# A change to a kernel

A Trainium2 kernel in Tile. Each change is traced through the code before it is run; then its result is given, and at the end why.

## The inputs

From the reference program:

~~~python
D_MODEL = 2048
BATCH = 1
SEQ = 128
DEPTH = 1
DEC_BATCH = 1
DEC_SEQ = 256
PAST_LEN = 128
GRID_W = 64
HEAD_DIM = 128
W_A = D_MODEL // 4
W_B = D_MODEL // 4
W_C = D_MODEL // 4
W_D = D_MODEL // 4
N_HEADS_A = W_A // HEAD_DIM
N_HEADS_B = W_B // HEAD_DIM
N_GROUPS_D = 4
GROUP_D = W_D // N_GROUPS_D
POOL_WINDOWS = (2, 4, 8, 16)
CHUNK_A = 64
CHUNK_B = 128
CONV_W = 3
D_FF = 5632
EPS = 1e-6
SPLIT_SIZES = (W_A,) * 5 + (W_B,) * 2 + (W_C,) * 3 + (W_D,)
D_IN = sum(SPLIT_SIZES)
SPLIT_POINTS = [int(v) for v in np.cumsum(SPLIT_SIZES)[:-1]]
kernel_name = 'hymba_style_diffusion_hgrn2_sgu_conv_pool_step'
_first_inputs = setup_inputs
_narrow_inputs = setup_inputs
~~~

The reference program's inputs, by name, type and shape:

~~~text
x_prompt: float32 [1, 128, 2048]
x_sample: float32 [1, 256, 2048]
c: float32 [1, 2048]
state_hgrn: float32 [1, 1, 2, 4, 128, 128]
c_ctx: float32 [2048]
w_ada: float32 [1, 2048, 12288]
b_ada: float32 [1, 12288]
norm_mix: float32 [1, 2048]
norm_ffn: float32 [1, 2048]
w_in: float32 [1, 2048, 5632]
lb_logits: float32 [1, 2, 512]
hgrn_norm: float32 [1, 512]
sgu_norm: float32 [1, 512]
w_sgu: float32 [1, 4, 128, 128]
b_sgu: float32 [1, 4, 128]
w_conv_c: float32 [1, 3, 512]
w_pool: float32 [1, 4, 128, 128]
pool_scale: float32 [1, 512]
w_out: float32 [1, 2048, 2048]
w_up: float32 [1, 2048, 11264]
w_conv_ffn: float32 [1, 3, 11264]
w_down: float32 [1, 5632, 2048]
norm_final: float32 [2048]
~~~

## The kernel

This version passes the check below.

~~~python
import numpy as np
import concourse.bass as bass
import concourse.tile as tile
from concourse import mybir
from concourse._compat import with_exitstack
F32 = mybir.dt.float32
F32R = mybir.dt.float32r
U8 = mybir.dt.uint8
AF = mybir.ActivationFunctionType
ALU = mybir.AluOpType
PSUM = bass.MemoryType.PSUM
P = 128
D = 2048
KD = D // P
T = 384
TP = 128
TS = 256
NG = 3
D_FF = 5632
GRID_W = 64
EPS = 1e-6
RANGES = ((0, TP, 0), (TP, T, 1))
WINDOWS = (2, 4, 8, 16)
LEVELS = (1, 2, 4, 8, 16, 32, 64)
PAD = 8
PW = PAD + TP + 2 * PAD + TS + PAD
OFF = (PAD, PAD + TP + 2 * PAD)
W_V, W_GBV, W_U, W_DX, W_CC, W_CH, W_CB, W_H0 = range(8)
N_WIN = 11
DUOS = ((W_V, W_GBV), (W_U, W_DX))
ROUNDS = ((0, 2), (2, 6), (6, 16))
ADA_PE = ((3, (0, 1)), (4, (0,)))
ADA_LAST = (4, (1,))
ADA_HELD = 8
ADA_DVE = ((2, (0, 1, 2, 3)), (5, (0, 1, 2, 3)))
START = ((), ((1,), (2,)), ((3, 4), (5, 6), (7,)))
WARM = (6, 8)
START_DVE = (3,)
RATE2 = 1.1
PARTS = ((0, 16), (16, 14), (30, 14))
SMALLS = (
    ("c", 32), ("norm_mix", 16), ("norm_ffn", 16), ("norm_final", 16), ("b_ada", 96),
    ("hgrn_norm", 4), ("sgu_norm", 4), ("pool_scale", 4), ("lb", 8),
    ("wcc", 12), ("wcf", 264),
)
T_DMA = 1.46
TABLES = (AF.Silu, AF.Sigmoid, AF.Gelu_apprx_tanh, AF.Exp, AF.Sqrt)
T_MM = 0.165
T_MM512 = 0.218
class Engine:
    def __init__(self, eng, pipe, key, fixed, slow, fast, quick):
        self._e, self._p, self._k = eng, pipe, key
        self._f, self._s, self._q, self._quick = fixed, slow, fast, quick
    table = None
    def __getattr__(self, name):
        f = getattr(self._e, name)
        if name == "dma_start":
            return f
        rate = self._q if name in self._quick else self._s
        def call(*args, **kw):
            out = kw["out"] if "out" in kw else args[0]
            n = 1
            for d in out.shape[1:]:
                n *= d
            cost = self._f + rate * n
            if name == "activation":
                cost += 0.09 * any(not isinstance(kw.get(x, 0.0), float) for x in ("scale", "bias"))
                func = kw.get("func", args[2])
                if func in TABLES and func != self.table:
                    self.table, cost = func, cost + 1.28
            self._p.book(self._k, cost)
            return f(*args, **kw)
        return call
class Pipe:
    def __init__(self, nc, pools, look_dma, look_split, backlog):
        self.nc = nc
        self.V = Engine(nc.vector, self, "d", 0.075, 1.04e-3, 0.52e-3, ("tensor_copy", "tensor_scalar"))
        self.S = Engine(nc.scalar, self, "a", 0.1, 0.83e-3, 0.83e-3, ())
        self.pools = pools
        self.LD, self.LS = look_dma, look_split
        self.backlog = backlog
        self.chunks = []
        self.threads = []
        self.now = 0.0
        self.clock = {"d": 0.0, "a": 0.0, "q": 12.0}
        self.end = 0.0
    def add(self, **chunk):
        self.chunks.append(dict(chunk, n=len(self.chunks)))
    def book(self, key, cost):
        self.clock[key] = max(self.clock[key], self.now) + cost
        self.end = max(self.end, self.clock[key])
    def dma(self, c):
        raw = self.pools[self.home(c)].tile([P, 1024], F32, tag="raw", name="raw")
        self.nc.sync.dma_start(raw, c["src"])
        c["raw"] = raw
        self.clock["q"] = max(self.clock["q"], self.now) + T_DMA
        c["there"] = self.clock["q"] + 2.0
    until = 0
    def home(self, c):
        if c.get("spare") is not None:
            return "spare"
        if "home" not in c:
            c["home"] = "pairs" if self.turn % 9 % 2 and c["n"] < self.until else "raw"
            self.turn += 1
        return c["home"]
    turn = 0
    def split(self, c):
        if not c.get("split", True):
            return 0
        def gen():
            c["hi"] = self.pools["hi"].tile([P, 1024], F32R, tag="hi", name="whi")
            c["lo"] = self.pools["lo"].tile([P, 1024], F32R, tag="lo", name="wlo")
            self.S.copy(c["hi"], c["raw"])
            yield
            self.V.tensor_sub(c["lo"], c["raw"], c["hi"].bitcast(F32))
        c["gen"] = gen()
        self.threads.insert(sum(t[0] in self.splits for t in self.threads), [c["gen"], c["there"]])
        self.splits.append(c["gen"])
        return 1
    splits = []
    hold = True
    def spawn(self, gen, delay=0.0):
        self.threads.append([gen, self.clock[delay] + 0.1 if isinstance(delay, str) else self.now + delay])
    def start(self, gen):
        self.spawn(gen)
        self.step(self.threads[-1])
    def step(self, th):
        self.end = self.now
        try:
            wait = next(th[0])
        except StopIteration:
            self.threads.remove(th)
            if th[0] in self.splits:
                self.splits.remove(th[0])
            return False
        th[1] = self.clock[wait] + 0.1 if isinstance(wait, str) else max(self.end, self.now) + (wait or 0.1)
        return True
    def run_threads(self):
        for th in list(self.threads):
            own = th[0] in self.splits
            if own and self.hold:
                continue
            while th in self.threads and th[1] <= self.now and (own or max(self.clock["d"], self.clock["a"]) - self.now < self.backlog):
                self.step(th)
    def finish(self, gen=None):
        while True:
            left = [th for th in self.threads if gen is None or th[0] is gen]
            if not left:
                return
            for th in left:
                while self.step(th):
                    pass
    def run(self):
        n = len(self.chunks)
        nxt, ahead, loaded = 0, 0, 0
        for c in sorted((c for c in self.chunks if "early" in c), key=lambda c: c["early"]):
            self.dma(c)
        for i in range(-1, n):
            while loaded < n:
                if "early" in self.chunks[loaded]:
                    loaded += 1
                    continue
                first = self.chunks[loaded].get("spare")
                if first is not None and i < first:
                    break
                if first is None:
                    home = self.home(self.chunks[loaded])
                    if sum(c.get("home") == home for c in self.chunks[i + 1:loaded]) >= self.LD[home]:
                        break
                self.dma(self.chunks[loaded])
                loaded += 1
            while nxt < loaded and ahead < self.LS + (i >= 0):
                ahead += self.split(self.chunks[nxt])
                nxt += 1
            if i < 0:
                continue
            c = self.chunks[i]
            ahead -= c.get("split", True)
            if c.get("pre"):
                c["pre"]()
            if self.now < c["there"]:
                self.now = c["there"]
                self.run_threads()
            if c.get("gen"):
                self.finish(c["gen"])
            for cost in c["mm"](c):
                self.now += cost
                self.run_threads()
            self.chunks[i] = c = {"spare": c.get("spare"), "home": c.get("home")}
@with_exitstack
def trunk(ctx, tc, a, o):
    nc = tc.nc
    const = ctx.enter_context(tc.tile_pool(name="const", bufs=1))
    wp = ctx.enter_context(tc.tile_pool(name="wp", bufs=1))
    sp = ctx.enter_context(tc.tile_pool(name="sp", bufs=20))
    hp = ctx.enter_context(tc.tile_pool(name="hp", bufs=1))
    tmp = ctx.enter_context(tc.tile_pool(name="tmp", bufs=2))
    psa = ctx.enter_context(tc.tile_pool(name="psa", bufs=5, space=PSUM))
    psm = ctx.enter_context(tc.tile_pool(name="psm", bufs=3, space=PSUM))
    class WPool:
        def __init__(self, bufs):
            self.bufs = bufs
        def tile(self, *args, **kw):
            return wp.tile(*args, bufs=self.bufs, **kw)
    class Spare:
        def tile(self, shape, dtype, tag, name):
            return sp.tile(shape, dtype, tag="s", name=name)
    class Pairs:
        def tile(self, shape, dtype, tag, name):
            return big(name)
    pipe = Pipe(nc, {"spare": Spare(), "pairs": Pairs(), "raw": WPool(5), "hi": WPool(3), "lo": WPool(3)}, {"raw": 5, "pairs": 4}, 2, 2.5)
    V, S, G, PE, SY = pipe.V, pipe.S, nc.gpsimd, nc.tensor, nc.sync
    def slot(name, dtype=F32, shape=(P, 4, T)):
        return sp.tile(list(shape), dtype, tag="s", name=name)
    def row_tile(name):
        return tmp.tile([P, T], F32, name=name, tag="t", bufs=3)
    def wide(name):
        return hp.tile([P, 512], F32, name=name, tag="v2", bufs=4)
    def pair(name):
        return big(name)[:, 0:2 * T].rearrange("p (i t) -> p i t", i=2)
    def big(name):
        return hp.tile([P, 1024], F32, name=name, tag="kq", bufs=4)
    def acc(name):
        return psa.tile([P, 512], F32, tag="acc", name=name)
    def misc(name):
        return psm.tile([P, 512], F32, tag="m", name=name)
    def pe(cost, out, *args, **kw):
        PE.matmul(out, *args, **kw)
        pipe.now += cost
    n_small = sum(n for _, n in SMALLS)
    x = [slot(f"x{i}") for i in range(4)]
    sm = const.tile([P, n_small], F32, name="sm")
    posr = const.tile([P, 32], F32, name="posr")
    pos = wide("pos")
    misc_c = const.tile([P, 2 * P], F32, name="misc_c")
    def load_x(i, t, q):
        q.dma_start(t, a["xT"][i * 512:(i + 1) * 512].rearrange("(k p) t -> p k t", p=P))
    load_x(0, x[0], SY)
    SY.dma_start(posr, a["pos_r"].rearrange("p k c -> p (k c)"))
    SY.dma_start(sm, a["smalls"])
    S.dma_start(misc_c, a["misc"])
    load_x(1, x[1], SY)
    S.dma_start(pos, a["pos_c"].rearrange("p k c -> p (k c)"))
    load_x(2, x[2], SY)
    load_x(3, x[3], SY)
    ident = misc_c[:, 0:P]
    ones = misc_c[:, P:2 * P]
    one1 = misc_c[:, P:P + 1]
    at, off = {}, 0
    for name, n in SMALLS:
        at[name] = sm[:, off:off + n]
        off += n
    cvec = at["c"].rearrange("p (k v) -> p k v", v=2)
    b_ada = at["b_ada"].rearrange("p (i k) -> p i k", k=KD)
    wcc = at["wcc"].rearrange("p (m w) -> p m w", w=3)
    wcf = at["wcf"].rearrange("p (m w) -> p m w", w=3)
    eps = const.tile([P, 1], F32, name="eps")
    G.memset(eps, EPS)
    warm = const.tile([P, 1], F32, name="warm")
    mhalf = const.tile([P, 4], F32, name="mhalf")
    G.memset(mhalf, -0.5)
    masks = const.tile([P, 8, P], U8, name="masks")
    mix = {}
    sqacc = const.tile([P, T], F32, name="sqacc")
    mods = const.tile([P, 6, KD, 2], F32, name="mods")
    def late_constants():
        lower_bounds()
        for i in range(2):
            m = wide("mload")
            G.dma_start(m, a["masks"][:, 512 * i:512 * (i + 1)])
            V.tensor_copy(masks[:, 4 * i:4 * i + 4].rearrange("p l t -> p (l t)"), m)
    def mixer_weights():
        t = slot("mixw", shape=(P, 12, P))
        mix["wsT"], mix["wpl"], mix["bsg"] = t[:, 0:4], t[:, 4:8], t[:, 8:12]
        G.dma_start(mix["wsT"], a["w_sguT"].rearrange("h s p -> s h p"))
        G.dma_start(mix["wpl"], a["w_pool"].rearrange("g i o -> i g o"))
        G.dma_start(mix["bsg"], a["b_sgu"].rearrange("(o n) -> o n", o=1).to_broadcast([P, 512]).rearrange("q (h p) -> q h p", h=4))
    def mixer_state():
        mix["st0"] = slot("st0", shape=(P, 8, P))
        G.dma_start(mix["st0"], a["state"].rearrange("d h k v -> k (d h) v"))
    lb8 = at["lb"]
    lbt = const.tile([P, 4, 8], F32, name="lbt")
    lb, omlb = lbt[:, 0], lbt[:, 1]
    def lower_bounds():
        V.tensor_max(lbt[:, 0], lb8, lb8)
        V.tensor_sub(lbt[:, 1], lb8, lbt[:, 0])
        S.activation(lbt[:, 2], lbt[:, 1], AF.Exp)
        V.reciprocal(lbt[:, 3], lbt[:, 2])
        V.tensor_mul(lbt[:, 2], lbt[:, 2], lbt[:, 3])
        V.tensor_sub(lb, lbt[:, 2], lbt[:, 2])
        V.tensor_scalar(out=omlb, in0=lb, scalar1=-1.0, scalar2=1.0, op0=ALU.mult, op1=ALU.add)
    pick = const.tile([P, 64], F32, name="pick")
    G.memset(pick, 0.0)
    G.memset(pick[:, 31:32], 1.0)
    svp = const.tile([P, 64], F32, name="svp")
    V.memset(svp, 0.0)
    sv = svp[:, 0:2 * KD].rearrange("p (k v) -> p k v", v=2)
    S.activation(sv, cvec, AF.Silu)
    S.activation(warm, eps, AF.Sqrt)
    def mean_square_rows(ps, sq):
        for g in range(NG):
            pe(0.21, ps[:, g:g + 1], sq[:, g * P:(g + 1) * P], one1, start=True, stop=True)
    def rstd_of(ps, n, count, name):
        r = tmp.tile([P, n], F32, name=f"{name}_r")
        V.tensor_scalar(out=r, in0=ps[:, 0:n], scalar1=1.0 / count, scalar2=EPS, op0=ALU.mult, op1=ALU.add)
        q = tmp.tile([P, n], F32, name=f"{name}_q")
        G.tensor_tensor(out=q, in0=r, in1=mhalf[:, 0:n], op=ALU.pow)
        return q
    def diags(q):
        out = []
        for g in range(NG):
            dg = tmp.tile([P, P], F32, name="dg", bufs=3)
            V.tensor_scalar(out=dg, in0=ident, scalar1=q[:, g:g + 1], scalar2=None, op0=ALU.mult)
            out.append(dg)
        return out
    def broadcast_rows(dst, dgs):
        for g in range(NG):
            pe(0.22, dst[:, g * P:(g + 1) * P], ones, dgs[g], start=True, stop=True)
    bc1 = tmp.tile([P, T], F32, name="bc1", bufs=1)
    def add_pos(xt, i, pos, posr):
        lat = xt[:, :, TP:T].rearrange("p k (r c) -> p k r c", c=GRID_W)
        if i < 2:
            add = posr[:, 16 * i:16 * i + 16].rearrange("p (k c) -> p k c", c=4).unsqueeze(3).to_broadcast([P, 4, 4, GRID_W])
        else:
            add = pos[:, 256 * (i - 2):256 * (i - 1)].rearrange("p (k c) -> p k c", c=GRID_W).unsqueeze(2).to_broadcast([P, 4, 4, GRID_W])
        for k in range(4):
            V.tensor_add(lat[:, k], lat[:, k], add[:, k])
    n1 = {}
    def input_squares(i):
        add_pos(x[i], i, pos, posr)
        n1[i] = slot("sq0")
        for k in range(0, 4, 2):
            S.activation(n1[i][:, k:k + 2], x[i][:, k:k + 2], AF.Square)
    def keep_warm(n):
        ps = misc("ps_warm")
        for _ in range(n):
            PE.matmul(ps[:, 0:2 * P], ident, misc_c, start=True, stop=True)
    def input_pairs(i):
        V.tensor_add(n1[i][:, 0:2], n1[i][:, 0:2], n1[i][:, 2:4])
    def input_sums(i):
        if i == 0:
            n1["ps"] = misc("ps_n1")
        for k in range(2):
            PE.matmul(n1["ps"][:, 0:T], ones, n1[i][:, k], start=i == 0 and k == 0, stop=i == 3 and k == 1)
    def input_norm():
        v1 = row_tile("v1")
        S.activation(v1, n1["ps"][:, 0:T], AF.Sqrt, bias=eps, scale=1.0 / D)
        V.reciprocal(bc1, v1)
    def columns(ps, n, place):
        tr = tmp.tile([P, 8, 32], F32, name="tr")
        V.transpose(tr[:, 0:n].rearrange("p j c -> p (j c)"), ps[:, 0:32 * n])
        j0 = 0
        for i, k0, m in place:
            dst = mods[:, i, k0:k0 + m]
            V.tensor_add(dst, tr[:, j0:j0 + m, 0:2], b_ada[:, i, k0:k0 + m].unsqueeze(2).to_broadcast([P, m, 2]))
            if i in (1, 4):
                nm = at["norm_mix" if i == 1 else "norm_ffn"][:, k0:k0 + m]
                V.scalar_tensor_tensor(out=dst, in0=dst, scalar=1.0, in1=nm.unsqueeze(2).to_broadcast([P, m, 2]), op0=ALU.add, op1=ALU.mult)
            j0 += m
    ada_ps = {}
    def ada_pe(src, key, k0, nk, place, then=None):
        w = 256 // nk
        def mm(c):
            if k0 == 0:
                ada_ps[key] = misc("ps_ada")
            ps = ada_ps[key]
            raw = c["raw"].rearrange("p (k s n) -> p k s n", k=nk, s=4)
            for k in range(k0, k0 + nk):
                for s in range(4):
                    PE.matmul(ps[32 * s:32 * s + 32, 0:w], svp[:, 2 * k:2 * k + 32], raw[:, k - k0, s], start=k == 0, stop=k == KD - 1, tile_position=(0, 32 * s))
                yield 0.07 + w * 0.00167
            if k0 + nk == KD:
                def later():
                    columns(ada_ps.pop(key), w // 32, place)
                    yield
                    if then:
                        then()
                pipe.spawn(later(), 0.2)
        return dict(src=src, mm=mm, split=False)
    def ada_mod_pe(i, halves=(0, 1)):
        return [ada_pe(a["w_ada_pe"][i - 2, h, k], (i, h), k, 1, [(i, 8 * h, 8)]) for h in halves for k in range(KD)]
    ada_acc, pending, ada_done = {}, [], {}
    def ada_dve(src, key, k2, place, then=None):
        def mm(c):
            raw = c["raw"].rearrange("p (k n) -> p k n", k=2)
            if k2 == 0:
                while len(pending) > 1:
                    pipe.finish(pending.pop(0))
                ada_acc[key] = [wide("aacc0"), wide("aacc1")]
            t = ada_acc[key]
            for kk in range(2):
                k = 2 * k2 + kk
                for v in range(2):
                    if k == 0:
                        V.tensor_scalar(out=t[v], in0=raw[:, kk], scalar1=sv[:, k, v:v + 1], scalar2=None, op0=ALU.mult)
                    else:
                        V.scalar_tensor_tensor(out=t[v], in0=raw[:, kk], scalar=sv[:, k, v:v + 1], in1=t[v], op0=ALU.mult, op1=ALU.add)
            if k2 == 7:
                def later():
                    ps = misc("ps_mod")
                    for v in range(2):
                        for s in range(4):
                            PE.matmul(ps[32 * s:32 * s + 32, 0:P], pick[:, 31 - v:63 - v], t[v][:, s * P:(s + 1) * P], start=v == 0, stop=v == 1, tile_position=(0, 32 * s))
                    pipe.now += 0.56
                    yield 0.4
                    columns(ps, 4, place)
                    yield
                    if then:
                        then()
                pending.append(later())
                ada_done[key] = pending[-1]
                pipe.spawn(pending[-1], "d")
            yield 0.0
        return dict(src=src, mm=mm, split=False)
    def ada_mod_dve(i, q4s):
        return [ada_dve(a["w_ada_dve"][i - 2, q4, k2], (i, q4), k2, [(i, 4 * q4, 4)]) for q4 in q4s for k2 in range(8)]
    def mm_a(out, wh, wl, xh, xl, first, last):
        PE.matmul(out, wh, xh, start=first, stop=False)
        PE.matmul(out, wh, xl, start=False, stop=False)
        PE.matmul(out, wl, xh, start=False, stop=last)
    def mm_b(out, xh, xl, wh, wl, first, last):
        PE.matmul(out, xh, wh, start=first, stop=False)
        PE.matmul(out, xh, wl, start=False, stop=False)
        PE.matmul(out, xl, wh, start=False, stop=last)
    def split_affine(src, hi, lo, A, B, bc):
        t = row_tile("ht")
        V.tensor_mul(t, src, bc)
        yield
        for t0, t1, v in RANGES:
            S.activation(t[:, t0:t1], t[:, t0:t1], AF.Identity, scale=A[:, v:v + 1], bias=B[:, v:v + 1])
        S.copy(hi, t)
        yield
        V.tensor_sub(lo, t, hi.bitcast(F32))
    hh, hl = [None] * 4, [None] * 4
    def h_slots(i, name):
        hh[i] = slot(f"{name}h{i}", F32R)
        hl[i] = slot(f"{name}l{i}", F32R)
    h_done, h_queue, h_workers = set(), [], []
    def h_worker():
        while h_queue:
            yield from h_make(h_queue.pop(0))
        h_workers.pop()
    def h_make(j):
        if j % 4 == 0:
            h_slots(j // 4, "h")
        parts = split_affine(x[j // 4][:, j % 4], hh[j // 4][:, j % 4], hl[j // 4][:, j % 4], mods[:, 1, j], mods[:, 0, j], bc1)
        if j == 0:
            yield next(parts)
            pipe.hold = False
            pipe.finish(pipe.splits[0])
        yield from parts
        h_done.add(j)
    z = {}
    yh, yl = [None] * 4, [None] * 4
    def y_slots(i):
        yh[i] = slot(f"yh{i}", F32R)
        yl[i] = slot(f"yl{i}", F32R)
    def need_h(n):
        while not all(k in h_done for k in range(n)):
            for th in list(pipe.threads):
                if th in pipe.threads and th[0] not in pipe.splits:
                    pipe.step(th)
    def win_shape(grp):
        return (NG, 512) if grp in (W_V, W_GBV) else (4, T)
    def win_product(grp, out, m, k, hi, lo, first, last):
        w = slice(m * P, (m + 1) * P)
        xh, xl = hh[k // 4][:, k % 4], hl[k // 4][:, k % 4]
        if grp in (W_V, W_GBV):
            mm_b(out, xh[:, w], xl[:, w], hi, lo, first, last)
            return 3 * T_MM512
        mm_a(out[:, 0:T], hi[:, w], lo[:, w], xh, xl, first, last)
        return 3 * T_MM
    def win_duo(i, k):
        def mm(c):
            need_h(k + 1)
            for n, grp in enumerate(DUOS[i]):
                n_acc, width = win_shape(grp)
                if k == 0:
                    z[grp] = slot(f"z{grp}", shape=(P, n_acc, width))
                for m in range(n_acc):
                    t = acc("acc0")
                    s = slice(512 * n, 512 * n + 512)
                    yield win_product(grp, t, m, k, c["hi"][:, s], c["lo"][:, s], True, True)
                    (ev_add if k else ev_first)(z[grp], m, t[:, 0:width])
        return dict(src=a["w_in_1"][i, k], mm=mm)
    def win_group(grp, rnd, evac):
        k_lo, k_hi = ROUNDS[rnd]
        n_acc, width = win_shape(grp)
        accs = []
        out = []
        for k0 in range(k_lo, k_hi, 2):
            def pre(k0=k0):
                if rnd < 2 or grp == 0:
                    need_h(k0 + 2)
                if rnd == 2 and k0 == k_lo:
                    if grp == 0:
                        mixer_weights()
                    if grp == W_CC:
                        late_constants()
                    if grp == W_H0:
                        mixer_state()
            def mm(c, k0=k0):
                if k0 == k_lo:
                    accs.extend(acc(f"acc{m}") for m in range(n_acc))
                    if rnd == 0:
                        z[grp] = slot(f"z{grp}", shape=(P, n_acc, width))
                hi = c["hi"].rearrange("p (k n) -> p k n", k=2)
                lo = c["lo"].rearrange("p (k n) -> p k n", k=2)
                for m in range(n_acc):
                    for kk in range(2):
                        yield win_product(grp, accs[m], m, k0 + kk, hi[:, kk], lo[:, kk], k0 + kk == k_lo, k0 + kk == k_hi - 1)
                    if k0 + 2 == k_hi:
                        evac(z[grp], m, accs[m][:, 0:width])
            out.append(dict(src=a["w_in"][grp, k0 // 2], mm=mm, pre=pre))
        return out
    def ev_first(zt, m, t):
        S.copy(zt[:, m], t)
    def ev_add(zt, m, t):
        V.tensor_add(zt[:, m], t, zt[:, m])
    def ev_gbv(zt, m, t):
        ev_add(zt, m, t)
        if m == NG - 1:
            pipe.spawn(sgu_norm(zt), "d")
    def sgu_norm(zt):
        ms = tmp.tile([P, 4], F32, name="ms")
        for g in range(NG):
            S.activation(zt[:, g], zt[:, g], AF.Gelu_apprx_tanh)
            yield False
        for g in range(NG):
            S.activation(wide("junk"), zt[:, g], AF.Square, accum_out=ms[:, g:g + 1])
            yield False
        yield "a"
        q = rstd_of(ms, NG, 512, "sg")
        yield 0.9
        for g in range(NG):
            S.activation(zt[:, g], zt[:, g], AF.Copy, scale=q[:, g:g + 1])
            yield False
    def ev_u(zt, m, t):
        ev_add(zt, m, t)
        if m == 3:
            pipe.spawn(sgu(zt), "d")
    def sgu(u):
        for h in range(4):
            S.activation(u[:, h], u[:, h], AF.Gelu_apprx_tanh)
            yield False
        gb = z.pop(W_GBV)
        for h in range(4):
            ps = misc("ps_sgu")
            for g in range(NG):
                pe(0.22, ps[:, g * P:(g + 1) * P], gb[:, g, h * P:(h + 1) * P], mix["wsT"][:, h], start=True, stop=True)
            yield
            t = row_tile("sgt").rearrange("p (g t) -> p g t", g=NG)
            V.scalar_tensor_tensor(out=t, in0=ps[:, 0:T].rearrange("p (g t) -> p g t", g=NG), scalar=at["sgu_norm"][:, h:h + 1],
                                   in1=mix["bsg"][:, h].unsqueeze(1).to_broadcast([P, NG, P]), op0=ALU.mult, op1=ALU.add)
            V.tensor_mul(u[:, h], t.rearrange("p g t -> p (g t)"), u[:, h])
            yield
    def ev_dx(zt, m, t):
        ev_add(zt, m, t)
        if m == 3:
            pipe.spawn(pool(z.pop(W_DX)), "d")
    def pool(d):
        inv = slot("inv")
        G.dma_start(inv.rearrange("p m t -> p (m t)"), a["invcnt"].rearrange("(o n) -> o n", o=1).to_broadcast([P, 4 * T]))
        yield 3.0
        y_slots(3)
        for m in range(4):
            w = WINDOWS[m]
            pad = wide("padx")
            G.memset(pad[:, 0:PW], 0.0)
            for (t0, t1, v) in RANGES:
                S.copy(pad[:, OFF[v]:OFF[v] + t1 - t0], d[:, m, t0:t1])
            yield
            cur, nxt, step = pad, wide("pads"), 1
            while step < w:
                n = PW - 2 * step + 1
                V.tensor_add(nxt[:, 0:n], cur[:, 0:n], cur[:, step:step + n])
                cur, nxt, step = nxt, cur, 2 * step
                yield
            for (t0, t1, v) in RANGES:
                s0 = OFF[v] - w // 2
                V.tensor_mul(nxt[:, t0:t1], cur[:, s0:s0 + t1 - t0], inv[:, m, t0:t1])
            V.tensor_sub(d[:, m], nxt[:, 0:T], d[:, m])
            yield
            ps = misc("ps_pool")
            pe(0.65, ps[:, 0:T], mix["wpl"][:, m], d[:, m], start=True, stop=True)
            sc = at["pool_scale"][:, m:m + 1]
            S.activation(yh[3][:, m], ps[:, 0:T], AF.Identity, scale=sc)
            yield
            V.scalar_tensor_tensor(out=yl[3][:, m], in0=ps[:, 0:T], scalar=sc, in1=yh[3][:, m].bitcast(F32), op0=ALU.mult, op1=ALU.subtract)
            yield
    def conv3(dst, src, w, m):
        for (t0, t1, v) in RANGES:
            V.scalar_tensor_tensor(out=dst[:, t0 + 1:t1], in0=src[:, t0:t1 - 1], scalar=w[:, m, 0:1], in1=dst[:, t0 + 1:t1], op0=ALU.mult, op1=ALU.add)
            V.scalar_tensor_tensor(out=dst[:, t0:t1 - 1], in0=src[:, t0 + 1:t1], scalar=w[:, m, 2:3], in1=dst[:, t0:t1 - 1], op0=ALU.mult, op1=ALU.add)
    def ev_ch(zt, m, t):
        ev_add(zt, m, t)
        V.tensor_mul(z[W_CC][:, m], z[W_CC][:, m], zt[:, m])
        S.activation(zt[:, m], z[W_CC][:, m], AF.Copy, scale=wcc[:, m, 1:2])
        if m == 3:
            pipe.spawn(conv(z[W_CC], zt), "a")
    def conv(cc, yc):
        for m in range(4):
            conv3(yc[:, m], cc[:, m], wcc, m)
            yield
        z.pop(W_CC)
    def ev_cb(zt, m, t):
        ev_add(zt, m, t)
        if m == 3:
            def mul():
                yc = z[W_CH]
                for m in range(4):
                    V.tensor_mul(yc[:, m], yc[:, m], zt[:, m])
                    yield
                z.pop(W_CB)
            pipe.spawn(mul(), "d")
    def ev_head(zt, m, t, hd):
        ev_add(zt, m, t)
        if m == 3:
            pipe.spawn(hgrn(zt, hd), "d")
    so = o["state"]
    def hgrn(zt, hd):
        z.pop(W_H0 + hd)
        vt, st0 = z[W_V], mix["st0"]
        Q, F, B = zt[:, 0], zt[:, 1], zt[:, 2]
        for d, y in enumerate((F, B)):
            S.activation(y, y, AF.Sigmoid)
        yield False
        for d, y in enumerate((F, B)):
            c = 4 * d + hd
            S.activation(y, y, AF.Identity, scale=omlb[:, c:c + 1], bias=lb[:, c:c + 1])
        S.activation(zt[:, 3], zt[:, 3], AF.Silu)
        yield
        wk = slot("hw")
        Vf, Vb, Uf, Ub = wk[:, 0], wk[:, 1], wk[:, 2], wk[:, 3]
        kq = pair("kq")
        KM, QM = kq[:, 0], kq[:, 1]
        S.activation(Vf, F, AF.Copy, scale=-1.0, bias=1.0)
        S.activation(Vb, B, AF.Copy, scale=-1.0, bias=1.0)
        V.tensor_mul(Uf, Q, F)
        V.tensor_mul(Ub, Q, B)
        yield
        V.tensor_add(KM, Vf, Vb)
        yield
        sc = Q.rearrange("p (g t) -> p g t", g=NG)
        def products(km, qm):
            ps = misc("ps_sc")
            for g in range(NG):
                s = slice(g * P, (g + 1) * P)
                pe(0.22, ps[:, s], km[:, s], qm[:, s], start=True, stop=True)
            return ps
        def merge(ps, lev):
            V.copy_predicated(sc, masks[:, lev].unsqueeze(1).to_broadcast([P, NG, P]), ps[:, 0:T].rearrange("p (g t) -> p g t", g=NG))
        def halves(ap, b):
            v = ap.rearrange("p (n two b) -> p n two b", two=2, b=b)
            return v[:, :, 0], v[:, :, 1]
        ps = products(KM, Q)
        yield
        merge(ps, 7)
        yield
        for lev, b in enumerate(LEVELS):
            n = T // (2 * b)
            (vf0, _), (_, vb1) = halves(Vf, b), halves(Vb, b)
            (_, uf1), (ub0, _) = halves(Uf, b), halves(Ub, b)
            (k0, k1), (q0, q1) = halves(KM, b), halves(QM, b)
            S.copy(k0, vf0)
            S.copy(k1, vb1)
            S.copy(q0, ub0)
            S.copy(q1, uf1)
            yield
            ps = products(KM, QM)
            (tf0, tf1), (tb0, tb1) = [[t[:, :, 0:1] for t in halves(y, b)] for y in (F, B)]
            V.tensor_mul(uf1, uf1, tf0.to_broadcast([P, n, b]))
            V.tensor_mul(vf0, vf0, tf1.to_broadcast([P, n, b]))
            V.tensor_mul(ub0, ub0, tb1.to_broadcast([P, n, b]))
            V.tensor_mul(vb1, vb1, tb0.to_broadcast([P, n, b]))
            V.tensor_mul(tf0, tf0, tf1)
            V.tensor_mul(tb0, tb0, tb1)
            yield
            merge(ps, lev)
            yield
        pt = misc("ps_vt")
        for i, (vv, g) in enumerate(((Vf, 0), (Vb, 0), (Vf, 1), (Vb, 2))):
            PE.transpose(pt[:, i * P:(i + 1) * P], vv[:, g * P:(g + 1) * P], ident)
        pipe.now += 0.8
        vT = wide("vT")
        S.copy(vT, pt)
        yield
        pS = misc("ps_st")
        for i, g in enumerate((0, 0, 1, 2)):
            pe(0.22, pS[:, i * P:(i + 1) * P], vT[:, i * P:(i + 1) * P], vt[:, g, hd * P:(hd + 1) * P], start=True, stop=True)
        sn = wide("sn")
        S.copy(sn[:, 0:2 * P], pS[:, 0:2 * P])
        G.dma_start(so[0:2, hd].rearrange("d k v -> k d v"), sn[:, 0:2 * P].rearrange("p (d v) -> p d v", d=2))
        yield
        for d, (tt, g) in enumerate(((F, 1), (B, 2))):
            V.scalar_tensor_tensor(out=sn[:, (2 + d) * P:(3 + d) * P], in0=st0[:, 4 * d + hd], scalar=tt[:, g * P:g * P + 1],
                                   in1=pS[:, (2 + d) * P:(3 + d) * P], op0=ALU.mult, op1=ALU.add)
        yield
        po = misc("ps_o")
        for g in range(NG):
            s = slice(g * P, (g + 1) * P)
            parts = [(vt[:, g, hd * P:(hd + 1) * P], sc[:, g])]
            if g == 1:
                parts += [(st0[:, hd], Uf[:, s]), (sn[:, 3 * P:4 * P], Ub[:, s])]
            if g == 2:
                parts += [(sn[:, 2 * P:3 * P], Uf[:, s]), (st0[:, 4 + hd], Ub[:, s])]
            for i, (l, r) in enumerate(parts):
                pe(0.22, po[:, s], l, r, start=i == 0, stop=i == len(parts) - 1)
        osb, o2 = KM, QM
        S.activation(o2, po[:, 0:T], AF.Square)
        S.copy(osb, po[:, 0:T])
        yield
        pm = misc("ps_ms")
        mean_square_rows(pm, o2)
        yield
        qn = rstd_of(pm, NG, P, "hg")
        yield 0.8
        dgs = diags(qn)
        yield
        pb = misc("ps_bc")
        broadcast_rows(pb, dgs)
        if yh[0] is None:
            y_slots(0)
        V.tensor_mul(osb, osb, zt[:, 3])
        yield
        V.scalar_tensor_tensor(out=osb, in0=osb, scalar=at["hgrn_norm"][:, hd:hd + 1], in1=pb[:, 0:T], op0=ALU.mult, op1=ALU.mult)
        yield
        S.copy(yh[0][:, hd], osb)
        yield
        V.tensor_sub(yl[0][:, hd], osb, yh[0][:, hd].bitcast(F32))
    def merge_streams(main, side, rate):
        due, side = 0.0, list(side)
        for c in main:
            pipe.add(**c)
            due += rate
            while side and due >= count(side[:1]):
                due -= count(side[:1])
                add_all(side.pop(0))
        return side
    def count(side):
        return sum(len(c) if isinstance(c, tuple) else 1 for c in side)
    def add_all(c):
        for b in c if isinstance(c, tuple) else (c,):
            pipe.add(**b)
    def pairs(cs):
        return [tuple(cs[i:i + 2]) for i in range(0, len(cs), 2)]
    def rounds(rnd, evac):
        if rnd:
            return [c for g in range(N_WIN) for c in win_group(g, rnd, evac)]
        out = [c for g in range(N_WIN) if g not in sum(DUOS, ()) for c in win_group(g, rnd, evac)]
        out.insert(1, win_duo(0, 1))
        out.insert(3, win_duo(1, 1))
        return out
    def make_h(js):
        h_queue.extend(js)
        for _ in range(min(2 - len(h_workers), len(js))):
            h_workers.append(1)
            pipe.spawn(h_worker())
    def ada_first(j):
        place = [(0, j, 1), (1, j, 1)]
        return [dict(ada_pe(a["w_ada_0"][j, k4], (0, -j), 4 * k4, 4, place, lambda: make_h((j,))), spare=-1) for k4 in range(4)]
    def ada_start(j2):
        def then():
            make_h((2 * j2, 2 * j2 + 1))
        place = [(0, 2 * j2, 2), (1, 2 * j2, 2)]
        if j2 in START_DVE:
            return [ada_dve(a["w_ada_1"][j2 - 1, k2], (0, j2), k2, place, then) for k2 in range(8)]
        return [ada_pe(a["w_ada_1"][j2 - 1, k2], (0, j2), 2 * k2, 2, place, then) for k2 in range(8)]
    def two_by_two(j2):
        cs = ada_start(j2)
        if j2 in START_DVE:
            return [cs[i:i + 2] for i in range(0, 8, 2)]
        return [[c] for c in pairs(cs)]
    for rnd, (k0, k1) in enumerate(ROUNDS):
        ada = [c for j2s in START[rnd] for cs in zip(*[two_by_two(j2) for j2 in j2s]) for b in cs for c in b]
        if rnd == 0:
            t0, t1, d0, d1 = ada_first(0), ada_first(1), win_duo(0, 0), win_duo(1, 0)
            for i, c in enumerate(t0 + [d0, t1[0], d1] + t1[1:]):
                c["early"] = i
            side = t0 + [d0] + t1 + [d1]
        else:
            main = rounds(rnd - 1, ev_first if rnd == 1 else ev_add)
            side = merge_streams(main, ada, count(ada) / (len(main) - 1.0))
        for c in side:
            add_all(c)
    evs = {W_V: ev_add, W_GBV: ev_gbv, W_U: ev_u, W_DX: ev_dx, W_CC: ev_add, W_CH: ev_ch, W_CB: ev_cb}
    last = []
    for g in range(N_WIN):
        if g == W_CB:
            before = len(last)
        last += win_group(g, 2, evs.get(g) or (lambda zt, m, t, hd=g - W_H0: ev_head(zt, m, t, hd)))
    side_dve = [c for i, q4s in ADA_DVE if i == 2 for c in ada_mod_dve(i, q4s)]
    side_pe = [c for i, hs in ADA_PE for c in ada_mod_pe(i, hs)]
    side_pe, held = side_pe[:-ADA_HELD], side_pe[-ADA_HELD:]
    mixed, side_pe = [], pairs(side_pe)
    while side_dve or side_pe:
        mixed += side_dve[:2] + side_pe[:1]
        side_dve, side_pe = side_dve[2:], side_pe[1:]
    mark = last[before]
    side2 = merge_streams(last, mixed, RATE2)
    pipe.until = next(i for i, c in enumerate(pipe.chunks) if c["mm"] is mark["mm"])
    x2, sq_left, FF = [None] * 4, [], {}
    def load_pos():
        P2["pos"] = wide("pos2")
        G.dma_start(P2["pos"], a["pos_c"].rearrange("p k c -> p (k c)"))
    P2 = {}
    def x_pos(i):
        add_pos(x2[i], i, P2["pos"], posr)
        yield
    def residual(t, m, gi):
        pipe.finish(ada_done[gi, m // 4])
        if gi == 2:
            pipe.finish(P2[m // 4])
        for t0, t1, v in RANGES:
            V.scalar_tensor_tensor(out=x2[m // 4][:, m % 4, t0:t1], in0=t[:, t0:t1], scalar=mods[:, gi, m, v:v + 1],
                                   in1=x2[m // 4][:, m % 4, t0:t1], op0=ALU.mult, op1=ALU.add)
    def squares(m):
        def gen():
            xt = x2[m // 4][:, m % 4]
            if m == 0:
                S.activation(sqacc, xt, AF.Square)
                return
            sq = row_tile("sq")
            S.activation(sq, xt, AF.Square)
            yield
            V.tensor_add(sqacc, sqacc, sq)
            sq_left.pop()
        if m:
            sq_left.append(m)
        pipe.spawn(gen(), "d")
    def split_y(i, src):
        y_slots(i)
        for m in range(4):
            S.copy(yh[i][:, m], src[:, m])
            yield
            V.tensor_sub(yl[i][:, m], src[:, m], yh[i][:, m].bitcast(F32))
    def wout_group(q4, ks, first, last):
        accs = []
        out = []
        for n, k0 in enumerate(ks):
            def pre(n=n):
                if first and q4 == 0:
                    if n == 0:
                        for i, src in ((2, W_CH), (1, W_U)):
                            P2["y", i] = split_y(i, z.pop(src))
                            pipe.spawn(P2["y", i])
                        load_pos()
                    if n in (2, 4):
                        pipe.finish(P2["y", 3 - n // 2])
                if first and n == 2:
                    x2[q4] = slot(f"xr{q4}")
                    load_x(q4, x2[q4], G)
                    P2[q4] = x_pos(q4)
                    pipe.spawn(P2[q4], 6.0)
                if last and q4 == 0 and n == 0:
                    pipe.finish()
                    z.pop(W_V)
            def mm(c, n=n, k0=k0):
                if n == 0:
                    accs.extend(acc(f"acc{m}") for m in range(4))
                hi = c["hi"].rearrange("p (k n) -> p k n", k=2)
                lo = c["lo"].rearrange("p (k n) -> p k n", k=2)
                for m in range(4):
                    w = slice(m * P, (m + 1) * P)
                    for kk in range(2):
                        k = k0 + kk
                        mm_a(accs[m][:, 0:T], hi[:, kk, w], lo[:, kk, w], yh[k // 4][:, k % 4], yl[k // 4][:, k % 4],
                             n == 0 and kk == 0, n == len(ks) - 1 and kk == 1)
                        yield 3 * T_MM
                    if n == len(ks) - 1:
                        residual(accs[m], 4 * q4 + m, 2)
                        if last:
                            squares(4 * q4 + m)
            out.append(dict(src=a["w_out"][q4, k0 // 2], mm=mm, pre=pre))
        return out
    main = [c for q4 in range(4) for c in wout_group(q4, (12, 14, 8, 10, 4, 6), True, False)]
    side2 = merge_streams(main, side2, count(side2) / 22.0)
    for c in side2:
        add_all(c)
    room = len(pipe.chunks)
    for q4 in range(4):
        for c in wout_group(q4, (0, 2), False, True):
            pipe.add(**c)
    last_mm = pipe.chunks[-1]["mm"]
    def then_norm(c):
        yield from last_mm(c)
        FF["norm"] = norm_h2()
        pipe.spawn(FF["norm"])
    pipe.chunks[-1]["mm"] = then_norm
    for c in held + ada_mod_pe(*ADA_LAST):
        pipe.add(**dict(c, spare=room))
    gh, gl = {}, {}
    def norm_rows():
        while sq_left:
            yield 0.3
        ps = misc("ps_n2")
        mean_square_rows(ps, sqacc)
        yield 0.3
        q = rstd_of(ps, NG, D, "n2")
        yield 0.9
        dgs = diags(q)
        yield
        bc = misc("ps_bc2")
        broadcast_rows(bc, dgs)
        yield 0.2
        S.copy(bc1, bc[:, 0:T])
        FF["bc"] = bc, bc1
    def norm_h2():
        h_done.clear()
        yield from norm_rows()
        bc_ps, bc = FF["bc"]
        def rest(k0):
            for k in range(k0, KD, 2):
                if hh2[k // 4] is None:
                    h_slots(k // 4, "h2")
                    hh2[k // 4] = True
                yield from split_affine(x2[k // 4][:, k % 4], hh[k // 4][:, k % 4], hl[k // 4][:, k % 4], mods[:, 4, k], mods[:, 3, k], bc_ps[:, 0:T] if k < 2 else bc)
                h_done.add(k)
        hh2 = [None] * 4
        for k0 in range(2):
            pipe.spawn(rest(k0))
    def g_slots(n):
        for i in range((n + 3) // 4):
            gh[i] = slot(f"gh{i}", F32R)
            gl[i] = slot(f"gl{i}", F32R)
    def up_group(part, i):
        b0, kb = PARTS[part][0] + 2 * i, 2 * i
        accs = []
        out = []
        for k2 in range(8):
            def pre(k2=k2):
                if k2 == 0 and i == 0:
                    if part == 0:
                        pipe.finish(FF["norm"])
                    g_slots(PARTS[part][1])
                if part == 0 and i == 0:
                    need_h(min(2 * k2 + 4, KD))
            def mm(c, k2=k2):
                if k2 == 0:
                    accs.extend([acc("acc0"), None, acc("acc2"), None])
                    accs[1], accs[3] = acc("acc1"), acc("acc3")
                hi = c["hi"].rearrange("p (k n) -> p k n", k=2)
                lo = c["lo"].rearrange("p (k n) -> p k n", k=2)
                for m in (0, 2, 1, 3):
                    w = slice(m * P, (m + 1) * P)
                    for kk in range(2):
                        k = 2 * k2 + kk
                        mm_a(accs[m][:, 0:T], hi[:, kk, w], lo[:, kk, w], hh[k // 4][:, k % 4], hl[k // 4][:, k % 4], k == 0, k == KD - 1)
                        yield 3 * T_MM
                    if k2 == 7 and m >= 2:
                        pipe.start(glu(accs[m - 2][:, 0:T], accs[m][:, 0:T], b0 + m - 2, kb + m - 2))
            out.append(dict(src=a["w_up"][b0 // 2, k2], mm=mm, pre=pre))
        return out
    def glu(av, ag, blk, kb):
        p, c = pair("glu"), pair("up")
        yv, yg, cv, cg = p[:, 0], p[:, 1], c[:, 0], c[:, 1]
        S.copy(cv, av)
        S.copy(cg, ag)
        S.activation(yg, cg, AF.Copy, scale=wcf[:, 44 + blk, 1:2])
        S.activation(yv, cv, AF.Copy, scale=wcf[:, blk, 1:2])
        yield
        conv3(yg, cg, wcf, 44 + blk)
        yield
        S.activation(yg, yg, AF.Silu)
        conv3(yv, cv, wcf, blk)
        yield
        V.tensor_mul(yv, yv, yg)
        yield
        S.copy(gh[kb // 4][:, kb % 4], yv)
        yield
        V.tensor_sub(gl[kb // 4][:, kb % 4], yv, gh[kb // 4][:, kb % 4].bitcast(F32))
        yield
    def down_group(part, q4):
        b0, n = PARTS[part]
        accs = []
        out = []
        for k2 in range(n // 2):
            def pre(k2=k2):
                if q4 == 0 and k2 == n // 2 - 1:
                    pipe.finish()
            def mm(c, k2=k2):
                if k2 == 0:
                    accs.extend(acc(f"acc{m}") for m in range(4))
                hi = c["hi"].rearrange("p (k n) -> p k n", k=2)
                lo = c["lo"].rearrange("p (k n) -> p k n", k=2)
                for m in range(4):
                    w = slice(m * P, (m + 1) * P)
                    for kk in range(2):
                        k = 2 * k2 + kk
                        mm_a(accs[m][:, 0:T], hi[:, kk, w], lo[:, kk, w], gh[k // 4][:, k % 4], gl[k // 4][:, k % 4], k == 0, k == n - 1)
                        yield 3 * T_MM
                    if k2 == n // 2 - 1:
                        residual(accs[m], 4 * q4 + m, 5)
                        if part == len(PARTS) - 1:
                            squares(4 * q4 + m)
            out.append(dict(src=a["w_down"][q4, b0 // 2 + k2], mm=mm, pre=pre))
        return out
    g2 = [c for i, q4s in ADA_DVE if i == 5 for c in ada_mod_dve(i, q4s)]
    for part, (b0, n) in enumerate(PARTS):
        ups = [c for i in range(n // 2) for c in up_group(part, i)]
        if part == 0:
            for c in ups[:8]:
                pipe.add(**c)
            ups = ups[8:]
        g2 = merge_streams(ups, g2, 0.6)
        for q4 in range(4):
            for c in down_group(part, q4):
                pipe.add(**c)
    keep_warm(WARM[0])
    for i in range(4):
        input_squares(i)
        if i:
            input_pairs(i - 1)
            input_sums(i - 1)
    input_pairs(3)
    input_sums(3)
    input_norm()
    pipe.chunks[4]["pre"] = lambda: (keep_warm(WARM[1]), need_h(1))
    pipe.run()
    pipe.finish()
    for _ in norm_rows():
        pass
    bc_ps, bc = FF["bc"]
    for m in range(KD):
        xt = x2[m // 4][:, m % 4]
        V.scalar_tensor_tensor(out=xt, in0=xt, scalar=at["norm_final"][:, m:m + 1], in1=bc_ps[:, 0:T] if m == 0 else bc, op0=ALU.mult, op1=ALU.mult)
        if m % 2 == 1:
            SY.dma_start(o["yT"][(m - 1) * P:(m + 1) * P].rearrange("(k p) t -> p k t", p=P), x2[m // 4][:, m % 4 - 1:m % 4 + 1])
def _constants():
    f32 = np.float32
    quarter = D // 4
    freq = np.exp(-np.log(f32(10000.0)) * np.arange(quarter, dtype=f32) / f32(quarter)).astype(f32)
    r = np.arange(TS // GRID_W, dtype=f32)[None, :] * freq[:, None]
    c = np.arange(GRID_W, dtype=f32)[None, :] * freq[:, None]
    pr = np.concatenate([np.sin(r), np.cos(r)], 0).astype(f32)
    pc = np.concatenate([np.sin(c), np.cos(c)], 0).astype(f32)
    s, t = np.arange(P)[:, None], np.arange(P)[None, :]
    masks = np.zeros((P, 8, P), f32)
    for i, b in enumerate(LEVELS):
        masks[:, i] = (s // (2 * b) == t // (2 * b)) & (s // b != t // b)
    masks[:, 7] = s == t
    inv = np.zeros((4, T), f32)
    for m, w in enumerate(WINDOWS):
        for t0, t1, _ in RANGES:
            n = t1 - t0
            pos = np.arange(n)
            cnt = np.clip(pos + w // 2, 0, n) - np.clip(pos - w // 2, 0, n)
            inv[m, t0:t1] = f32(1.0) / cnt.astype(f32)
    mi = np.zeros((P, 2 * P), f32)
    mi[:, 0:P] = np.eye(P)
    mi[:, P:2 * P] = 1.0
    def tiles(v):
        return np.ascontiguousarray(v.reshape(8, P, -1).transpose(1, 0, 2))
    return {"pos_r": tiles(pr), "pos_c": tiles(pc), "masks": masks.reshape(P, 8 * P), "invcnt": inv.reshape(-1), "misc": mi}
def _chunks(w, nk, cols):
    k = w.shape[0] // P
    out = []
    for cs in cols:
        g = np.concatenate([w[:, c0:c1] for c0, c1 in cs], 1)
        out.append(g.reshape(k // nk, nk, P, -1).transpose(0, 2, 1, 3).reshape(k // nk, P, -1))
    return np.stack(out)
def _weights(i):
    def cut(n, width, base=0):
        return [[(base + c, base + c + width)] for c in range(0, n, width)]
    def strips(nk, cols, tiles):
        c = _chunks(wa, nk, cols)
        return c.reshape(*c.shape[:3], nk, tiles, 4, 32).swapaxes(4, 5).reshape(c.shape)
    wa, wi, wo, wu, wd = (np.asarray(i[n])[0] for n in ("w_ada", "w_in", "w_out", "w_up", "w_down"))
    q, v, ff, fb, g, u, gbv, cb, cc, ch, dx = (512 * n for n in range(11))
    win = [[(c, c + 512)] for c in (v, gbv, u, dx, cc, ch, cb)]
    win += [[(c + h * P, c + (h + 1) * P) for c in (q, ff, fb, g)] for h in range(4)]
    up = [[(b, b + 256), (D_FF + b, D_FF + b + 256)] for b in range(0, D_FF, 256)]
    return {
        "w_ada_0": strips(4, [[(s * D + j, s * D + j + P) for s in range(2)] for j in (0, P)], 2),
        "w_ada_1": strips(2, [[(s * D + j, s * D + j + 256) for s in range(2)] for j in range(256, D, 256)], 4),
        "w_ada_pe": np.stack([strips(1, cut(D, 1024, m * D), 8) for m in range(2, 6)]),
        "w_ada_dve": np.stack([strips(2, cut(D, 512, m * D), 4) for m in range(2, 6)]),
        "w_in_1": _chunks(wi[:2 * P], 1, [win[g] + win[h] for g, h in DUOS]),
        "w_in": _chunks(wi, 2, win),
        "w_out": _chunks(wo, 2, cut(D, 512)),
        "w_up": _chunks(wu, 2, up),
        "w_down": _chunks(wd, 2, cut(D, 512)),
    }
def _layout(i):
    def col(v):
        v = np.asarray(v).reshape(-1)
        return v.reshape(-1, P).T
    xT = np.concatenate([np.asarray(i["x_prompt"])[0], np.asarray(i["x_sample"])[0]], 0).T
    cc = np.stack([np.asarray(i["c_ctx"]), np.asarray(i["c"])[0]], -1)
    parts = {
        "c": cc.reshape(KD, P, 2).transpose(1, 0, 2).reshape(P, 32),
        "norm_mix": col(i["norm_mix"]), "norm_ffn": col(i["norm_ffn"]), "norm_final": col(i["norm_final"]),
        "b_ada": col(i["b_ada"]), "hgrn_norm": col(i["hgrn_norm"]), "sgu_norm": col(i["sgu_norm"]),
        "pool_scale": col(i["pool_scale"]), "lb": col(i["lb_logits"]),
        "wcc": np.asarray(i["w_conv_c"])[0].reshape(3, 4, P).transpose(2, 1, 0).reshape(P, 12),
        "wcf": np.asarray(i["w_conv_ffn"])[0].reshape(3, 88, P).transpose(2, 1, 0).reshape(P, 264),
    }
    sm = np.concatenate([parts[n] for n, _ in SMALLS], 1)
    out = {
        "smalls": sm, "xT": xT,
        "state": np.asarray(i["state_hgrn"])[0, 0],
        "w_sguT": np.asarray(i["w_sgu"])[0].transpose(0, 2, 1),
        "b_sgu": np.asarray(i["b_sgu"]).reshape(-1),
        "w_pool": np.asarray(i["w_pool"])[0],
    }
    out.update(_weights(i))
    out.update(_constants())
    return {n: np.ascontiguousarray(v) for n, v in out.items()}
def kernel(**inputs):
    import concourse.bacc as bacc
    from concourse.bass_utils import run_bass_kernel_spmd
    nc = bacc.Bacc("TRN2", target_bir_lowering=False, num_devices=1)
    arrays = _layout(inputs)
    ins = {n: nc.dram_tensor(f"in_{n}", v.shape, mybir.dt.from_np(v.dtype), kind="ExternalInput").ap() for n, v in arrays.items()}
    outs = {
        "yT": nc.dram_tensor("out_yT", (D, T), F32, kind="ExternalOutput").ap(),
        "state": nc.dram_tensor("out_state", (2, 4, P, P), F32, kind="ExternalOutput").ap(),
    }
    with tile.TileContext(nc) as tc, tc.manual_schedule():
        trunk(tc, ins, outs)
    r = run_bass_kernel_spmd(nc, [{f"in_{n}": v for n, v in arrays.items()}], core_ids=[0])
    got = r.results[0]
    y = got["out_yT"].T
    st = got["out_state"]
    return (np.ascontiguousarray(y[:TP])[None], np.ascontiguousarray(y[TP:])[None], st.reshape(1, 1, 2, 4, P, P))
~~~

## The check

Each version is built for the chip and then run in the instruction-level simulator with its race detector on. The run must end, and the outputs must be finite and agree with the reference within bounds. A version can fail by a data race, a semaphore race, a deadlock, NaN or inf, wrong values, a read of memory that it has not written, or a refusal by the build. The simulator fills memory that was never written with NaN and refuses most reads of bytes that still belong to an earlier tile. Tile gives a tile its slot at its first write; tiles of one tag take their slots in the order in which the code first writes them, while other ready work may be reordered; a deadlock over slots is found when the kernel is built.

## Change 1, to the kernel above

~~~diff
--- before.py
+++ after.py
@@ -29,7 +29,7 @@
 N_WIN = 11
 DUOS = ((W_V, W_GBV), (W_U, W_DX))
 ROUNDS = ((0, 2), (2, 6), (6, 16))
-ADA_PE = ((3, (0, 1)), (4, (0,)))
+ADA_PE = ((3, (0,)), (4, (0,)), (3, (1,)))
 ADA_LAST = (4, (1,))
 ADA_HELD = 8
 ADA_DVE = ((2, (0, 1, 2, 3)), (5, (0, 1, 2, 3)))
@@ -887,7 +887,9 @@
         FF["norm"] = norm_h2()
         pipe.spawn(FF["norm"])
     pipe.chunks[-1]["mm"] = then_norm
-    for c in held + ada_mod_pe(*ADA_LAST):
+    for c in held:
+        pipe.add(**c)
+    for c in ada_mod_pe(*ADA_LAST):
         pipe.add(**dict(c, spare=room))
     gh, gl = {}, {}
     def norm_rows():
~~~

### Trace

1. Hunk one: `ADA_PE` reorders 48 one-k chunks into (3, half 0), (4, half 0), (3, half 1). It touches the `misc` PSUM tag "m" through `ada_ps` and `mods[:,3]`, `mods[:,4]`. Hunk two: `held` (8 chunks) loses `spare=room`, so its raw tiles move from tag "s" to tag "raw". The 16 `ADA_LAST` chunks keep `spare=room`.

2. Which columns are held now? `side_pe[-ADA_HELD:]` takes k = 8..15 of the last entry, (3, 1). The entry for (4, 0) now finishes in the merged stream, so `mods[:,4,0:8]` and `mods[:,3,0:8]` are emitted before the norm. `mods[:,3,8:16]` comes after the last held chunk. `mods[:,4,8:16]` comes after the last `ADA_LAST` chunk. No key repeats, and each accumulation runs `start=k == 0` to `stop=k == KD - 1`. PSUM grouping is sound.

3. Who reads them? `norm_h2` spawns `rest(0)` and `rest(1)`, whose `split_affine` emits `S.activation(..., scale=A[:, v:v + 1], bias=B[:, v:v + 1])` with A = `mods[:,4,k]`. `rest` never finishes an `ada` thread. `need_h` stands in the `up_group` pre, after all `ADA_LAST` chunks, and forces steps rather than holding them. Only the modelled clock keeps the read behind the write.

4. Load order before the change. At index i, raw loading stops with five raw chunks ahead, so `loaded` = i+6. The w_out tail is room..room+7, and at i = room+2 loading reaches the first spare chunk and issues all 24. Call the end of w_out t0; six chunks of about 3.96 µs remain. The last arrival is near 25 × 1.46 + 2 = 38.5 µs after that point, about t0+15.

5. Load order after. The held chunks, room+8..room+15, count against the five raw tiles. The spare chunk room+16 is reached only when i+6 = room+16, at i = room+10, the third held chunk. Each held `mm` yields once, 0.07 + 256 × 0.00167 = 0.5 µs, so this is about t0+1. Held room+13, +14 and +15 are issued at t0, t0+0.5 and t0+1, with the queue clock at about 1.46, 2.92 and 4.38. Sixteen spare loads follow: 4.38 + 16 × 1.46 + 2 puts the last near t0+30. Its `there` wait makes `pipe.now` step through those arrivals, calling `run_threads` each time.

6. When is k = 8 emitted? `norm_rows` adds 0.63 and 0.66 µs of PE and waits of 0.3, 0.3, 0.9 and 0.2, plus draining `sq_left`: roughly t0+5. Each k needs about two resumptions, after the multiply and after activation plus copy. Steps book about 1 µs; `run_threads` is called about twice per 1.46 µs arrival, so a step happens about every 1.46 µs. Thread 0 handles 0, 2, 4, 6 before 8: about 12 µs, hence near t0+17 or t0+18. Up to three weight splits add about 3 µs on ScalarE, giving about t0+21.

7. Can the backlog limit 2.5 hold it to t0+30? It compares booked V and S clocks with `now`. The 16 rows book only about 1.12 µs each on ScalarE, and `now` keeps moving with the arrivals. It does not supply ten more microseconds. Before, the write near t0+15 preceded the read near t0+17; now it trails by about ten. The activation for k = 8 is therefore emitted before `columns` writes `mods[:,4,8]`.

8. Does `mods[:,3,8]` arrive in time? The last held chunk arrives near t0+6.4, its `columns` soon after: before t0+17. That half closes.

9. Do the slots close? The "s" demand falls by eight spare tiles; the 16 remaining are emitted near t0+1, before the h2 slots. Held raws are read by PE with `split=False` and use five rotating "raw" buffers, released by their matmuls in order. No cycle appears.

10. What does the early read give? `mods` is a `const` tile with `bufs=1`, already holding its slot through earlier writes, so no earlier tile owns those bytes. Dependencies follow emission order: the later write becomes ordered after this read. The scale bytes for column 8 were never written and hold NaN, which passes through `Identity` into `hh`/`hl`, then every up-projection accumulation and `yT`.

11. The strongest fault is the early read of `mods[:,4,8:16]`. The clock sums are estimates, but the margin is about ten microseconds. The forecast is NaN, with an unwritten-memory report as the nearby alternative.

Verdict before the run: it produces NaN or inf (chance of passing: 17 in 100).

### Result

The version read memory that it had not written, or went out of bounds.

~~~text
RuntimeError: Attempt to read data for sbuf tensor mods_101 (id: 19) accessed memory that's uninitialized
~~~

## Trying a fix

Steps 3, 7 and 11 found it: `mods_101` (id 19) is the const tile `mods`, most likely its columns `mods[:,4,8:16]`. A repair must hold each read until its `columns` is emitted; gating `rest` by key does so whatever the modelled clock says.

~~~diff
--- before.py
+++ after.py
@@ -373,4 +373,5 @@
                 def later():
                     columns(ada_ps.pop(key), w // 32, place)
+                    ada_done[key] = True
                     yield
                     if then:
@@ -914,4 +915,6 @@
         def rest(k0):
             for k in range(k0, KD, 2):
+                while not all((i, k // 8) in ada_done for i in (3, 4)):
+                    yield
                 if hh2[k // 4] is None:
                     h_slots(k // 4, "h2")
~~~

Both halves of `mods[:,3]` and `mods[:,4]` are now written in program order before `split_affine` reads them. The wait stands before `h_slots` and `row_tile`, so it holds no new tile. `need_h` steps the `later` threads too, after every `ADA_LAST` chunk, so the loop ends. Keys (3, h) and (4, h) clash with none used by `residual`. The remaining risk is a slot cycle among `s` or `m` tiles from the shifted order, which looks small. Chance of passing: 87 in 100.

The patched version passed the check.

The run confirms that the read outran its write, since ordering the two was enough; it does not show which column was read, and the patched version was not run on a chip. The patch cures the fault and keeps both hunks. It orders a little more than the fault needs: the gate also holds `V.tensor_mul(t, src, bc)`, which reads no `mods`.

## Why change 1 failed

Tile's dependencies follow emission order, so nothing makes a read wait for a write that the code emits later. The message reports bytes of `mods` that were unwritten when they were read.

Before the change only timing protected these lines: the burst of 24 spare loads at i = room+2 brought the last raw tiles in early. A chip would be harmed too: by this emission order ScalarE would scale by whatever SBUF held.

The trace in hindsight. The mechanism was right, but the outcome named first was not: the trace forecast NaN, and the run stopped on the read itself. Steps 5 to 7 decided it: the last spare arrival near t0+30 against a read near t0+21.

Step 10 is false in "hold NaN, which passes through `Identity`": the simulator refused the read. Step 11 is false in "The forecast is NaN"; its "nearby alternative" was the result.

Step 6 is off in "Up to three weight splits add about 3 µs on ScalarE": the up-projection loads queue behind the sixteen spare loads and arrive after about t0+31, so no split runs before then and the read is nearer t0+18, which leaves the finding unchanged.

The thread timing in step 6 is an estimate.

To carry over. When a change moves loads between buffer pools in a schedule steered by a modelled clock, check that every reader of the results is still emitted after the write, by the fixed order of the code or by an explicit guard, since a dependency cannot reach forward to a later write.
